# Slot spacing of the sliding-window attention units in the SWA projection and early output-projection plan

A Trainium2 kernel in raw Bass, reviewed for correctness before it was run.

## The reference

~~~python
import jax, jax.numpy as jnp
from jax import lax
import numpy as np
D_MODEL = 2048
BATCH = 1
SEQ = 256
DEPTH = 2
CHUNK = 64
N_MIXERS = 2
N_LAYERS_A = (DEPTH + 1) // 2
N_LAYERS_B = DEPTH // 2
FOX_HEADS = 16
FOX_HEAD_DIM = D_MODEL // FOX_HEADS
FOX_QKV = FOX_HEADS * FOX_HEAD_DIM
FOX_IN = 3 * FOX_QKV + FOX_HEADS
FOX_Q_BLOCK = 128
FOX_FORGET_BIAS = 3.0
SWA_Q_HEADS = 32
SWA_KV_HEADS = 4
SWA_HEAD_DIM = D_MODEL // SWA_Q_HEADS
SWA_Q = SWA_Q_HEADS * SWA_HEAD_DIM
SWA_KV = SWA_KV_HEADS * SWA_HEAD_DIM
SWA_IN = SWA_Q + 2 * SWA_KV
SWA_WINDOW = 128
SWA_WIN_CHUNKS = SWA_WINDOW // CHUNK
ROPE_THETA = 10000.0
D_FF = 11 * D_MODEL // 4
CONV_WIDTH = 3
EPS = 1e-6
kernel_name = "fox_swa_sink_convglu_hybrid"
def rms_norm(x, g):
    xf = x.astype(jnp.float32)
    y = xf * lax.rsqrt(jnp.mean(xf * xf, axis=-1, keepdims=True) + EPS)
    return (y * g.astype(jnp.float32)).astype(x.dtype)
def rope(x, pos):
    d = x.shape[-1]
    half = d // 2
    inv_freq = ROPE_THETA ** (-jnp.arange(half, dtype=jnp.float32) / half)
    ang = pos.astype(jnp.float32)[:, None] * inv_freq[None, :]
    cos = jnp.cos(ang)[:, None, :]
    sin = jnp.sin(ang)[:, None, :]
    xf = x.astype(jnp.float32)
    x1, x2 = xf[..., :half], xf[..., half:]
    return jnp.concatenate([x1 * cos - x2 * sin, x2 * cos + x1 * sin], axis=-1).astype(x.dtype)
def forgetting_attention(q, k, v, log_f):
    b, s, h, d = q.shape
    nqb = s // FOX_Q_BLOCK
    scale = d ** -0.5
    c = jnp.cumsum(log_f, axis=1)
    c_k = c.transpose(0, 2, 1)[:, :, None, :]
    k_pos = jnp.arange(s)
    q_blocks = q.reshape(b, nqb, FOX_Q_BLOCK, h, d).transpose(1, 0, 2, 3, 4)
    c_blocks = c.reshape(b, nqb, FOX_Q_BLOCK, h).transpose(1, 0, 3, 2)
    q_pos = k_pos.reshape(nqb, FOX_Q_BLOCK)
    def one_block(args):
        qi, ci, pi = args
        logits = jnp.einsum('bqhd,bkhd->bhqk', qi, k).astype(jnp.float32) * scale
        logits = logits + (ci[..., None] - c_k)
        causal = pi[:, None] >= k_pos[None, :]
        logits = jnp.where(causal, logits, -jnp.inf)
        p = jax.nn.softmax(logits, axis=-1).astype(v.dtype)
        return jnp.einsum('bhqk,bkhd->bqhd', p, v)
    out = lax.map(one_block, (q_blocks, c_blocks, q_pos))
    return out.transpose(1, 0, 2, 3, 4).reshape(b, s, h, d)
def shift_chunks(xc, n):
    if n == 0:
        return xc
    nc = xc.shape[1]
    return jnp.pad(xc, ((0, 0), (n, 0), (0, 0), (0, 0), (0, 0)))[:, :nc]
def sliding_window_sink_attention(q, k, v, sinks):
    b, s, hq, d = q.shape
    hkv = k.shape[2]
    g = hq // hkv
    nc = s // CHUNK
    scale = d ** -0.5
    qc = q.reshape(b, nc, CHUNK, hkv, g, d)
    kc = k.reshape(b, nc, CHUNK, hkv, d)
    vc = v.reshape(b, nc, CHUNK, hkv, d)
    kw = jnp.concatenate([shift_chunks(kc, n) for n in range(SWA_WIN_CHUNKS - 1, -1, -1)], axis=2)
    vw = jnp.concatenate([shift_chunks(vc, n) for n in range(SWA_WIN_CHUNKS - 1, -1, -1)], axis=2)
    logits = jnp.einsum('bcqkgd,bcjkd->bckgqj', qc, kw).astype(jnp.float32) * scale
    lag = SWA_WIN_CHUNKS - 1 - jnp.arange(SWA_WIN_CHUNKS * CHUNK) // CHUNK
    valid = jnp.arange(nc)[:, None] >= lag[None, :]
    logits = jnp.where(valid[None, :, None, None, None, :], logits, -jnp.inf)
    sink = sinks.astype(jnp.float32).reshape(hkv, g)[None, None, :, :, None, None]
    m = jnp.maximum(jnp.max(logits, axis=-1, keepdims=True), sink)
    p = jnp.exp(logits - m)
    denom = jnp.sum(p, axis=-1, keepdims=True) + jnp.exp(sink - m)
    p = (p / denom).astype(v.dtype)
    out = jnp.einsum('bckgqj,bcjkd->bcqkgd', p, vw)
    return out.reshape(b, s, hq, d)
def fox_mixer(h, w_in, f_bias, q_g, k_g, w_out):
    b, s, _ = h.shape
    proj = h @ w_in
    q, k, v, f = jnp.split(proj, [FOX_QKV, 2 * FOX_QKV, 3 * FOX_QKV], axis=-1)
    q = rms_norm(q.reshape(b, s, FOX_HEADS, FOX_HEAD_DIM), q_g)
    k = rms_norm(k.reshape(b, s, FOX_HEADS, FOX_HEAD_DIM), k_g)
    v = v.reshape(b, s, FOX_HEADS, FOX_HEAD_DIM)
    log_f = jax.nn.log_sigmoid((f + f_bias).astype(jnp.float32))
    o = forgetting_attention(q, k, v, log_f)
    return o.reshape(b, s, FOX_QKV) @ w_out
def swa_mixer(h, w_in, q_g, k_g, sinks, w_out):
    b, s, _ = h.shape
    pos = jnp.arange(s)
    proj = h @ w_in
    q, k, v = jnp.split(proj, [SWA_Q, SWA_Q + SWA_KV], axis=-1)
    q = rope(rms_norm(q.reshape(b, s, SWA_Q_HEADS, SWA_HEAD_DIM), q_g), pos)
    k = rope(rms_norm(k.reshape(b, s, SWA_KV_HEADS, SWA_HEAD_DIM), k_g), pos)
    v = v.reshape(b, s, SWA_KV_HEADS, SWA_HEAD_DIM)
    o = sliding_window_sink_attention(q, k, v, sinks)
    return o.reshape(b, s, SWA_Q) @ w_out
def causal_depthwise_conv(x, w, bias):
    width = w.shape[0]
    s = x.shape[1]
    xp = jnp.pad(x, ((0, 0), (width - 1, 0), (0, 0)))
    y = bias
    for j in range(width):
        y = y + xp[:, j:j + s] * w[j]
    return y
def conv_glu_ffn(h, w_up, conv_w, conv_b, w_down):
    gu = h @ w_up
    gate, up = jnp.split(gu, 2, axis=-1)
    gate = causal_depthwise_conv(gate, conv_w, conv_b)
    return (jax.nn.silu(gate) * up) @ w_down
def setup_inputs(seed: int = 0) -> dict:
    key = jax.random.key(seed)
    ks = jax.random.split(key, 17)
    def normal(k, shape, scale):
        return jax.random.normal(k, shape, jnp.float32) * scale
    out_scale = (2 * DEPTH) ** -0.5
    return {
        "x": normal(ks[0], (BATCH, SEQ, D_MODEL), 1.0),
        "attn_norm": 1.0 + normal(ks[1], (DEPTH, D_MODEL), 0.1),
        "ffn_norm": 1.0 + normal(ks[2], (DEPTH, D_MODEL), 0.1),
        "fox_w_in": normal(ks[3], (N_LAYERS_A, D_MODEL, FOX_IN), D_MODEL ** -0.5),
        "fox_f_bias": FOX_FORGET_BIAS + normal(ks[4], (N_LAYERS_A, FOX_HEADS), 0.5),
        "fox_q_norm": 1.0 + normal(ks[5], (N_LAYERS_A, FOX_HEAD_DIM), 0.1),
        "fox_k_norm": 1.0 + normal(ks[6], (N_LAYERS_A, FOX_HEAD_DIM), 0.1),
        "fox_w_out": normal(ks[7], (N_LAYERS_A, FOX_QKV, D_MODEL), FOX_QKV ** -0.5 * out_scale),
        "swa_w_in": normal(ks[8], (N_LAYERS_B, D_MODEL, SWA_IN), D_MODEL ** -0.5),
        "swa_q_norm": 1.0 + normal(ks[9], (N_LAYERS_B, SWA_HEAD_DIM), 0.1),
        "swa_k_norm": 1.0 + normal(ks[10], (N_LAYERS_B, SWA_HEAD_DIM), 0.1),
        "swa_sinks": normal(ks[11], (N_LAYERS_B, SWA_Q_HEADS), 0.5),
        "swa_w_out": normal(ks[12], (N_LAYERS_B, SWA_Q, D_MODEL), SWA_Q ** -0.5 * out_scale),
        "ffn_w_up": normal(ks[13], (DEPTH, D_MODEL, 2 * D_FF), D_MODEL ** -0.5),
        "ffn_conv_w": normal(ks[14], (DEPTH, CONV_WIDTH, D_FF), CONV_WIDTH ** -0.5),
        "ffn_conv_b": normal(ks[15], (DEPTH, D_FF), 0.02),
        "ffn_w_down": normal(ks[16], (DEPTH, D_FF, D_MODEL), D_FF ** -0.5 * out_scale),
    }
def reference(x, attn_norm, ffn_norm, fox_w_in, fox_f_bias, fox_q_norm, fox_k_norm,
              fox_w_out, swa_w_in, swa_q_norm, swa_k_norm, swa_sinks, swa_w_out,
              ffn_w_up, ffn_conv_w, ffn_conv_b, ffn_w_down):
    for i in range(DEPTH):
        slot = i // N_MIXERS
        h = rms_norm(x, attn_norm[i])
        if i % N_MIXERS == 0:
            x = x + fox_mixer(h, fox_w_in[slot], fox_f_bias[slot], fox_q_norm[slot],
                              fox_k_norm[slot], fox_w_out[slot])
        else:
            x = x + swa_mixer(h, swa_w_in[slot], swa_q_norm[slot], swa_k_norm[slot],
                              swa_sinks[slot], swa_w_out[slot])
        h = rms_norm(x, ffn_norm[i])
        x = x + conv_glu_ffn(h, ffn_w_up[i], ffn_conv_w[i], ffn_conv_b[i], ffn_w_down[i])
    return x
_drawn_inputs = setup_inputs
def setup_inputs(seed=0):
    import zlib
    import numpy as np
    out = dict(_drawn_inputs(seed))
    spreads = {}
    factors = {'fox_q_norm': 3.259,
     'fox_k_norm': 3.726,
     'swa_q_norm': 7.133,
     'swa_k_norm': 7.045,
     'swa_sinks': 8.0,
     'ffn_conv_b': 6.973}
    for name, (base, spread) in spreads.items():
        noise = np.random.default_rng([zlib.crc32(name.encode()), seed]).standard_normal(out[name].shape)
        drawn = base * np.exp(spread * noise) if base else spread * noise
        out[name] = __import__('jax').numpy.asarray(drawn.astype(out[name].dtype))
    for name, factor in factors.items():
        out[name] = (out[name] * factor).astype(out[name].dtype)
    return out
~~~

## The kernel before

This version passed the check below.

Parts that the change does not touch are left out, as marked.

~~~python
from contextlib import ExitStack
import numpy as np
import concourse.bass as bass
from concourse import mybir
F32 = mybir.dt.float32
F32R = mybir.dt.float32r
ACT = mybir.ActivationFunctionType
ALU = mybir.AluOpType
AX_X = mybir.AxisListType.X
P = 128
D = 2048
T = 256
TT = T // P
KT = D // P
FF = 11 * D // 4
FT = FF // P
LAYERS = 2
EPS = 1e-6
FOX_H, FOX_D = 16, 128
FOX_GROUPS = FOX_H // 4
SWA_H, SWA_KV, SWA_D = 32, 4, 64
SWA_GROUPS = SWA_H // 4
CHUNK = 64
NEG = -1e30
RAW = 4
UNIT = 1024
GROUP4 = 8
DOWN_UNITS = FT // 2
UP_GROUPS = FF // 512
OUT_UNITS = KT * D // UNIT
U_FOX = 0
F_AT = 8
U_FOX_OUT = U_FOX + 24 * FOX_GROUPS + 2
U_FFN = [U_FOX_OUT + OUT_UNITS, 0]
U_SWA = U_FFN[0] + 2 * GROUP4 * UP_GROUPS + 4 * DOWN_UNITS
SWA_CHUNKS = 5
U_SWA_OUT = U_SWA + 8 * SWA_CHUNKS
U_FFN[1] = U_SWA_OUT + OUT_UNITS
U_END = U_FFN[1] + 2 * GROUP4 * UP_GROUPS + 4 * DOWN_UNITS
def constant_table():
# ... lines 41 to 50 left out
    parts["sin"] = tokens(np.sin(ang) * np.where(j < half, -1.0, 1.0)[None, :])
    at, cols = {}, 0
    for name, a in parts.items():
        at[name] = (cols, cols + a.shape[1])
        cols += a.shape[1]
    return np.concatenate([a.astype(np.float32) for a in parts.values()], axis=1), at
def trunk(nc, x, attn_norm, ffn_norm, fox_w_in, fox_f_bias, fox_q_norm, fox_k_norm, fox_w_out,
          swa_w_in, swa_q_norm, swa_k_norm, swa_sinks, swa_w_out, ffn_w_up, ffn_conv_w,
# ... lines 59 to 61 left out
    c_rows = nc.dram_tensor("c_rows", (FOX_H, T), F32, kind="Internal").ap()
    with ExitStack() as ctx:
        def sem(name):
            return ctx.enter_context(nc.semaphore(name))
        place = [nc.sbuf_base + (-nc.sbuf_base) % 512]
        def sb(name, shape, dt=F32, at=None):
            size = int(np.prod(shape[1:])) * 4
            size += -size % 32
            if at is None:
                at = place[0]
                place[0] += size
            assert at + size <= nc.sbuf_usable_end, (name, at + size)
            return nc.alloc_sbuf_tensor_at(name, shape, dt, offset=at)
        xk = sb("xk", [P, TT, D])
        hs = sb("hs", [P, KT, 2, T], F32R)
# ... lines 77 to 96 left out
        region = place[0]
        gs = sb("gs", [P, UP_GROUPS, 4, 2, T], F32R, at=region)
        inr = [region]
        place[0] = region + FT * 2 * T * 4
        def rg(name, shape, dt=F32):
# ... lines 102 to 104 left out
            assert inr[0] <= region + FT * 2 * T * 4
            return sb(name, shape, dt, at=inr[0] - size)
        oT = rg("oT", [P, KT, 2, T], F32R)
        own = inr[0]
        qT = rg("qT", [P, 4, T])
        vt = rg("vt", [P, TT, 4 * FOX_D])
        sc = rg("sc", [P, 2, 3 * P])
        pr = rg("pr", [P, 4, 3 * P])
        pT = rg("pT", [P, 4, 3 * P])
        bt = rg("bt", [P, FOX_H, 3, P])
        mask = rg("mask", [P, P])
        nc_k = rg("nc_k", [P, T])
        fz = rg("fz", [P, T])
        fe = rg("fe", [P, T])
        fm = rg("fm", [P, T])
        ones_t = rg("ones_t", [P, T])
        ssh = rg("ssh", [P, TT * 4])
        lnh = rg("lnh", [P, TT * 4])
        rh = rg("rh", [P, TT * 4])
        mx = rg("mx", [P, 4, 2])
        nm = rg("nm", [P, 4, 2])
        ls = rg("ls", [P, 4, 2])
        rl = rg("rl", [P, 4, 2])
        qg = rg("qg", [P, 1])
        kg = rg("kg", [P, 1])
        qg0 = rg("qg0", [P, 1])
        fb = rg("fb", [P, 1])
        qtok = sb("qtok", [P, TT, 4 * FOX_D], at=hf_at)
        kT = sb("kT", [P, 4, T], at=ybuf_at)
        inr[0] = own
        swa_tab = rg("swa_tab", [P, 2, TT, SWA_D])
        rot = rg("rot", [P, 4, TT, SWA_D])
        qw = rg("qw", [P, TT, 8, SWA_D])
        t1 = rg("t1", [P, TT, 8, SWA_D])
        t2 = rg("t2", [P, TT, 8, SWA_D])
        qc = rg("qc", [P, 2, 4, 2, CHUNK])
        ssw = rg("ssw", [P, TT * 8])
        lnw = rg("lnw", [P, TT * 8])
        rw = rg("rw", [P, TT, 8])
        kz = rg("kz", [P, SWA_KV, 2, T])
        vb = rg("vb", [P, 3, SWA_KV, 3 * SWA_D])
        prs = rg("prs", [P, 4, 4, P])
        pTs = rg("pTs", [P, 2, 4, P])
        mxs = rg("mxs", [P, 4, 4])
        nms = rg("nms", [P, 4, 4])
        sds = rg("sds", [P, 4, 4])
        ess = rg("ess", [P, 4, 4])
        lss = rg("lss", [P, 4, 4])
        rls = rg("rls", [P, 4, 4])
        nsk = rg("nsk", [P, SWA_GROUPS, 2])
        gq = sb("gq", [P, SWA_D])
        gk = sb("gk", [P, SWA_D])
        sinks = sb("sinks", [P, SWA_H])
        small = sb("small", [FT, 4 * LAYERS, P], at=ybuf_at)
        grow = sb("grow", [KT, 2 * LAYERS, P], at=hf_at)
        ps = ctx.enter_context(nc.psum_tensor("ps", [P, 8, 512], F32))
        w_land = [sem(f"w_land{s}") for s in range(RAW)]
        x_land = [sem(f"x_land{q}") for q in range(4)]
        i_land = sem("i_land")
        c_land = sem("c_land")
        f_land = sem("f_land")
        s_land = sem("s_land")
        o_land = sem("o_land")
        hi_ready = sem("hi_ready")
        lo_ready = sem("lo_ready")
        unit_done = sem("unit_done")
        v_set = sem("v_set")
        p_tab = sem("p_tab")
        v_tab = sem("v_tab")
        g_land = sem("g_land")
        p_xt = sem("p_xt")
        v_x = sem("v_x")
        a_ss = sem("a_ss")
        v_ss = sem("v_ss")
        p_ss = sem("p_ss")
        a_rln = sem("a_rln")
        a_r = sem("a_r")
        a_rlc = sem("a_rlc")
        a_rc = sem("a_rc")
        a_hh = sem("a_hh")
        v_hl = sem("v_hl")
        a_fz = sem("a_fz")
        v_f = sem("v_f")
        a_f = sem("a_f")
        v_c = sem("v_c")
        f_sq = sem("f_sq")
        f_rd = sem("f_rd")
        f_ln = sem("f_ln")
        f_rk = sem("f_rk")
        f_qn = sem("f_qn")
        f_qt = sem("f_qt")
        f_qe = sem("f_qe")
        f_v = sem("f_v")
        b_land = sem("b_land")
        v_bm = sem("v_bm")
        v_gain = sem("v_gain")
        w_sq = sem("w_sq")
        w_rd = sem("w_rd")
        w_ln = sem("w_ln")
        w_rk = sem("w_rk")
        w_qn = sem("w_qn")
        w_t = sem("w_t")
        w_rope = sem("w_rope")
        w_qt = sem("w_qt")
        w_qe = sem("w_qe")
        v_gq = sem("v_gq")
        v_rot = sem("v_rot")
        g_zero = sem("g_zero")
        a_kz = sem("a_kz")
        a_vw = sem("a_vw")
        v_sink = sem("v_sink")
        s_s = sem("s_s")
        s_mx = sem("s_mx")
        s_nm = sem("s_nm")
        s_sd = sem("s_sd")
        s_ex = sem("s_ex")
        s_l = sem("s_l")
        s_rl = sem("s_rl")
        s_pn = sem("s_pn")
        s_pt = sem("s_pt")
        s_ptc = sem("s_ptc")
        s_pv = sem("s_pv")
        s_oh = sem("s_oh")
        s_ol = sem("s_ol")
        a_v = sem("a_v")
        p_s = sem("p_s")
        v_mx = sem("v_mx")
        v_nm = sem("v_nm")
        v_pn = sem("v_pn")
        a_ex = sem("a_ex")
        v_rl = sem("v_rl")
        p_pt = sem("p_pt")
        a_pt = sem("a_pt")
        p_pv = sem("p_pv")
        a_oh = sem("a_oh")
        v_ol = sem("v_ol")
        a_g = sem("a_g")
        v_gate = sem("v_gate")
        v_gr = sem("v_gr")
        v_yr = sem("v_yr")
        v_tap = sem("v_tap")
        a_silu = sem("a_silu")
        a_u = sem("a_u")
        v_up = sem("v_up")
        v_gu = sem("v_gu")
        a_gh = sem("a_gh")
        v_glo = sem("v_glo")
        p_half = sem("p_half")
        v_out = sem("v_out")
        def rows(w, k0, kk, c0, cc):
            return w[k0 * P:(k0 + kk) * P, c0:c0 + cc].rearrange("(k p) c -> p k c", p=P)
        fox_in, swa_in = fox_w_in[0], swa_w_in[0]
        fox_cols = [0, D, 2 * D]
        F0 = 3 * D + FOX_H - P
        OUT_EARLY = 4
        SWA_OUT_EARLY = 12
        FOX_ORDER = [(g, j) for g in range(4) for j in range(8)]
        SWA_ORDER = [(g, j) for g in (0, 1) for j in range(6)] + [(g, j) for g in (0, 1) for j in (6, 7)] + FOX_ORDER[16:]
        def fox_unit(i):
            return U_FOX + (i if i < F_AT else i + 2)
        def x_after(n, g):
            return 4 * (n - 1) + g + 1
        def fox_plan():
            steps = []
            for p in range(FOX_GROUPS + 1):
                h, a, m = 4 * p, 4 * (p - 1), 2 * p
                new = {7: [("sq", m), ("rd", m), ("ln", m), ("qn", m)],
                       9: [("qt", 2 * m), ("qe", 2 * m)],
                       10: [("qt", 2 * m + 1), ("qe", 2 * m + 1)],
                       15: [("sq", m + 1), ("rd", m + 1), ("ln", m + 1), ("qn", m + 1)],
                       16: [("bm", p)],
                       17: [("qt", 2 * m + 2), ("qe", 2 * m + 2)],
                       18: [("S", h), ("S", h + 1), ("qt", 2 * m + 3), ("qe", 2 * m + 3), ("mx", h), ("mx", h + 1)],
                       19: [("ex", h), ("ex", h + 1)],
                       20: [("S", h + 2), ("S", h + 3), ("pn", h), ("pn", h + 1), ("mx", h + 2), ("mx", h + 3)],
                       21: [("ex", h + 2), ("ex", h + 3)],
                       22: [("PT", h), ("pn", h + 2), ("pn", h + 3)],
                       23: [("PT", h + 1), ("evac_f", p)]}
                old = {0: [("PT", a + 2), ("PV", a), ("oh", a)], 1: [("PT", a + 3), ("PV", a + 1), ("oh", a + 1)],
                       2: [("PV", a + 2), ("oh", a + 2)], 3: [("PV", a + 3), ("oh", a + 3)]}
                first = {0: [("xt", 0, 1), ("prep", 0, 3), ("ss", 0, 2)], 1: [("xt", 0, 2), ("ss", 0, 3)], 3: [("xt", 0, 3)],
                         4: [("tab", 0), ("sum", 0)], 5: [("rcol", 0), ("stats", 0)],
                         7: [("unit", U_FOX + F_AT, "f", 0, 0), ("unit", U_FOX + F_AT + 1, "f", 0, 1)],
                         8: [("gain", 0)], 10: [("f1", 0)], 11: [("f2", 0)], 12: [("send", 0)], 14: [("spread", 0)]}
                for i in range(24 if p < FOX_GROUPS else OUT_EARLY):
                    if p < FOX_GROUPS:
                        steps.append(("unit", fox_unit(24 * p + i), "QKV"[i // 8], p, i % 8))
                        steps += new.get(i, [])
                    else:
                        steps.append(("unit", U_FOX_OUT + i, "o", 0, i))
                    if p == 0:
                        steps += first.get(i, [])
                    else:
                        steps += old.get(i, [])
            return steps
        def swa_plan():
            steps = []
            for slot in range(8 * SWA_CHUNKS + SWA_OUT_EARLY):
                before, after = [], []
                for c in range(1, SWA_CHUNKS):
                    for i in range(4):
                        u, at = 4 * (c - 1) + i, slot - (8 * c + 12 + i)
                        before += {1: [("ex2", u), ("pn2", u)], 4: [("oh2", u)]}.get(at, [])
                        after += {0: [("S2", u)], 2: [("PT2", u)], 3: [("PV2", u)]}.get(at, [])
                chain = {0: [("xt", 2, 3), ("prep", 2, 3)], 1: [("rot", 0)], 2: [("sum", 2)], 4: [("rcol", 2)], 9: [("wv", 0)]}.get(slot, [])
                c, at = divmod(slot - 7, 8)
                if 0 <= c < SWA_CHUNKS:
                    chain += {0: [("wsq", c), ("wrd", c)], 1: [("wln", c), ("wqn", c)], 2: [("wr1", c)], 3: [("wr2", c)],
                              4: [("wqt", c), ("wqe", c)]}.get(at, [])
                steps += [s for kind in ("oh2", "ex2", "pn2") for s in before if s[0] == kind]
                if slot < 8 * SWA_CHUNKS:
                    steps.append(("unit", U_SWA + slot, "W", slot // 8, slot % 8))
                else:
                    n = slot - 8 * SWA_CHUNKS
                    steps.append(("unit", U_SWA_OUT + n, "o") + SWA_ORDER[n])
                steps += [s for kind in ("PV2", "PT2", "S2") for s in after if s[0] == kind]
                steps += chain
            return steps
        def border_steps(units, n, last):
            steps, waiting = [], None
            for u, kind, g, j in units:
                if j == last:
                    steps.append(("res", n, g, u))
                steps.append(("unit", u, kind, g, j))
                if n <= 3 and waiting is not None:
                    steps += [("xt", n, waiting), ("prep", n, waiting)]
                    waiting = None
                if n <= 3 and j == last:
                    steps.append(("ss", n, g))
                    waiting = g
            return steps
        def out_plan(base, first, n):
            order = FOX_ORDER if n == 1 else SWA_ORDER
            return border_steps([(base + i, "o") + order[i] for i in range(first, OUT_UNITS)], n, 7)
        def down_plan(layer):
            base = U_FFN[layer] + 16 * UP_GROUPS
            return border_steps([(base + i, "d", i // DOWN_UNITS, i % DOWN_UNITS) for i in range(4 * DOWN_UNITS)],
                                2 * layer + 2, DOWN_UNITS - 1)
        def head_bank(h):
            return 4 + h % 2
        def unit_bank(u):
            return 4 + u % 2
        def key_start(c):
            return (0, 0, CHUNK, 2 * CHUNK)[c]
        def stats_bank(n):
            return 5 if n == 0 else 7
        def stats_no(n):
            return (1, 2, 0, 3)[n]
        def group_bank(kind, g):
            if kind in "QKV":
                return 2 * ((3 * g + "QKV".index(kind)) % 2)
            if kind == "s":
                return (2, 0, 2, 6)[g]
            return 6 if kind == "o" and g == 3 else 2 * (g % 2)
        def swa_tile(c):
            return 4 if c == 0 else 8
        def xt_banks(n, g):
            return (4, 6, 2, 4)[g] if n == 0 else 4
        def proj_banks(u):
            return 6
        def q_chunks(m):
            return qc[:, m % 2, :, :, :]
        def out_half(u, h):
            c0 = 2 * CHUNK * (u % 2)
            return oT[:, 2 * (u // 2):2 * (u // 2) + 2, h, c0:c0 + 2 * CHUNK].rearrange("p f (c t) -> p f c t", c=2)
        def out_acc(u):
            return ps[:, 7, 0:2 * P].rearrange("p (c f t) -> p f c t", c=2, f=2)
        GAIN = (0, 2, 1, 3)
        block = ctx.enter_context(nc.Block())
        @block.sync
        def _(sp):
            def load(u, src, slot):
                n = src.shape[1]
                if not isinstance(u, int) or u >= RAW:
                    sp.wait_ge(lo_ready, u - RAW + 1)
                sp.dma_start(raw[slot][:, :].rearrange("p (k c) -> p k c", k=n), src)\
                    .then_inc(w_land[slot], 16)
            def fox_load(p, i):
                u = fox_unit(24 * p + i)
                load(u, rows(fox_in, 2 * (i % 8), 2, fox_cols[i // 8] + 512 * p, 512), u % RAW)
            for q, units in enumerate(((0, 1), (2, 3), (4,), (5,))):
                for t in range(TT):
                    c = slice(512 * q, 512 * q + 512)
                    sp.dma_start(xk[:, t, c], x[0, t * P:(t + 1) * P, c]).then_inc(x_land[q], 16)
                for i in units:
                    fox_load(0, i)
            cs = lambda name: consts[:, col[name][0]:col[name][1]]
            for p in range(FOX_GROUPS):
                for j in range(24):
                    if p == 0 and j < 6:
                        continue
                    if p == 0 and j == F_AT:
                        for i in range(2):
                            load(U_FOX + F_AT + i, rows(fox_in, 8 * i, 8, F0, P), (U_FOX + F_AT + i) % RAW)
                        for dst, src in ((mask[:, 0:P], cs("causal")),
                                         (qg0[:, :], fox_q_norm[0].rearrange("(p a) -> p a", a=1)),
                                         (kg[:, :], fox_k_norm[0].rearrange("(p a) -> p a", a=1))):
                            sp.dma_start(dst, src).then_inc(f_land, 16)
                        sp.wait_ge(v_set, 4)
                        sp.dma_start(fb[112:128, :], fox_f_bias[0].rearrange("(p a) -> p a", a=1)).then_inc(f_land, 16)
                    if p == 1 and j == 0:
                        sp.dma_start(gq[:, :], swa_q_norm[0].partition_broadcast(P)).then_inc(s_land, 16)
                        sp.dma_start(gk[:, :], swa_k_norm[0].partition_broadcast(P)).then_inc(s_land, 16)
                        sp.dma_start(sinks[:, :], swa_sinks[0].partition_broadcast(P)).then_inc(s_land, 16)
                    fox_load(p, j)
            for n in range(OUT_UNITS):
                load(U_FOX_OUT + n, rows(fox_w_out[0], 2 * (n % 8), 2, 512 * (n // 8), 512), (U_FOX_OUT + n) % RAW)
            def ffn_loads(layer):
                base = U_FFN[layer]
                with sp.Fori(0, UP_GROUPS) as i:
                    for j in range(16):
                        w = ffn_w_up[layer].rearrange("(k p) (h g c) -> p k h g c", p=P, h=2, c=512)
                        k0 = 2 * (j % 8)
                        load(base + 16 * i + j, w[:, k0:k0 + 2, j // 8, i, :], (base + j) % RAW)
                base += 16 * UP_GROUPS
                with sp.Fori(0, 2) as i:
                    for j in range(2 * DOWN_UNITS):
                        w = ffn_w_down[layer].rearrange("(k p) (i g c) -> p k i g c", p=P, i=2, c=512)
                        k0 = 2 * (j % DOWN_UNITS)
                        load(base + 2 * DOWN_UNITS * i + j, w[:, k0:k0 + 2, i, j // DOWN_UNITS, :],
                             (base + j) % RAW)
            ffn_loads(0)
            sp.wait_ge(unit_done, U_SWA - 8)
            sp.dma_start(swa_tab[:, :, :, :].rearrange("p a t d -> p (a t d)"), consts[:, col["cos"][0]:col["sin"][1]]).then_inc(s_land, 16)
            for n in range(8 * SWA_CHUNKS):
                c0 = 512 * (n // 8 - 1) if n >= 8 else D
                load(U_SWA + n, rows(swa_in, 2 * (n % 8), 2, c0, 512), (U_SWA + n) % RAW)
            for n, (g, j) in enumerate(SWA_ORDER):
                load(U_SWA_OUT + n, rows(swa_w_out[0], 2 * j, 2, 512 * g, 512), (U_SWA_OUT + n) % RAW)
            ffn_loads(1)
            for q in range(4):
                if q < 3:
                    sp.wait_ge(v_x, x_after(4, q))
                for t in range(TT):
                    if q == 3:
                        sp.wait_ge(v_out, t + 1)
                    c = slice(512 * q, 512 * q + 512)
                    sp.dma_start(out[0, t * P:(t + 1) * P, c], xk[:, t, c]).then_inc(o_land, 16)
            sp.wait_ge(o_land, 8 * 16)
        @block.scalar
        def _(act):
            cs = lambda name: consts[:, col[name][0]:col[name][1]]
            act.preload_act_table_set("natural_log_exp_and_others")
            act.dma_start(ident[:, :], cs("ident")).then_inc(i_land, 16)
            for n, g in enumerate((attn_norm, ffn_norm)):
                act.dma_start(grow[:, 2 * n:2 * n + 2, :], g.rearrange("l (k p) -> k l p", p=P)).then_inc(g_land, 16)
            for l in range(LAYERS):
                act.dma_start(small[:, 4 * l:4 * l + 3, :],
                              ffn_conv_w[l].rearrange("j (f p) -> f j p", p=P)).then_inc(c_land, 16)
                act.dma_start(small[:, 4 * l + 3, :], ffn_conv_b[l].rearrange("(f p) -> f p", p=P)).then_inc(c_land, 16)
            def conv_hi(u, slot):
                act.wait_ge(w_land[slot], 16 * (u // RAW + 1))
                if u >= RAW:
                    act.wait_ge(unit_done, u - RAW + 1)
                act.activation(whi[slot][:, :], raw[slot][:, :], ACT.Copy).then_inc(hi_ready, 1)
            def conv_hi_loop(first, step, i, j):
                u0 = first + j
                act.wait_ge(w_land[u0 % RAW], (step // RAW * 16) * i + 16 * (u0 // RAW + 1))
                act.wait_ge(unit_done, step * i + (u0 - RAW + 1))
                act.activation(whi[u0 % RAW][:, :], raw[u0 % RAW][:, :], ACT.Copy).then_inc(hi_ready, 1)
            def square_x(n, g):
                c = slice(512 * g, 512 * g + 512)
                if n:
                    act.wait_ge(v_x, x_after(n, g))
                else:
                    act.wait_ge(x_land[g], TT * 16)
                if 4 * n + g:
                    act.wait_ge(a_ss, 4 * n + g)
                if n == 1:
                    act.wait_ge(f_rd, 2 * FOX_GROUPS)
                for t in range(TT):
                    last = act.activation(sqj[:, t, :], xk[:, t, c], ACT.Square, accum_out=ssp[:, t, g:g + 1])
                last.then_inc(a_ss, 1)
            def prep(n, g):
                for q in range(4):
                    k = 4 * g + q
                    if q % 2 == 0:
                        act.wait_ge(p_xt, 8 * n + k // 2 + 1)
                    act.activation(hs[:, k, 0, :], ps[:, xt_banks(n, g) + q // 2, T * (q % 2):T * (q % 2) + T], ACT.Copy,
                                   scale=gains[:, GAIN[n], k:k + 1]).then_inc(a_hh, 1)
            def stats(n):
                b = stats_bank(n)
                act.wait_ge(p_ss, stats_no(n))
                act.activation(rln[:, :], ps[:, b, 0:T], ACT.Ln, bias=eps[:, 0:1], scale=1.0 / D).then_inc(a_rln, 1)
                act.wait_ge(a_rln, stats_no(n))
                act.activation(rbc[:, :], rln[:, :], ACT.Exp, scale=-0.5).then_inc(a_r, 1)
            def step(s):
                kind, n = s[0], s[1]
                if kind == "unit":
                    if n + RAW < U_END:
                        conv_hi(n + RAW, (n + RAW) % RAW)
                elif kind == "ss":
                    square_x(n, s[2])
                elif kind == "prep":
                    prep(n, s[2])
                elif kind == "stats":
                    stats(n)
                elif kind == "rcol":
                    act.wait_ge(v_ss, n + 1)
                    act.activation(rlc[:, :], ssum[:, :], ACT.Ln, bias=eps[:, 0:1], scale=1.0 / D).then_inc(a_rlc, 1)
                    act.wait_ge(a_rlc, n // 2 + 1)
                    act.activation(rcol[:, :], rlc[:, :], ACT.Exp, scale=-0.5).then_inc(a_rc, 1)
# ... lines 507 to 542 left out
                elif kind == "qe":
# ... lines 544 to 546 left out
                    if p:
                        act.wait_ge(p_s, 4 * p)
                    act.activation((kT if m % 2 else qT)[:, 2 * e:2 * e + 2, :], ps[:, 7, :].rearrange("p (h t) -> p h t", h=2),
                                   ACT.Copy, scale=(kg if m % 2 else qg)[:, 0:1]).then_inc(f_qe, 1)
                elif kind == "evac_f":
                    act.wait_ge(unit_done, fox_unit(24 * n + 23) + 1)
# ... lines 553 to 577 left out
                elif kind == "wqe":
                    act.wait_ge(w_qt, n + 1)
                    if n == 0:
# ... lines 581 to 586 left out
                        last.then_inc(a_kz, 1)
                    else:
                        for g in (2 * n - 2, 2 * n - 1):
                            if g >= 2:
# ... lines 591 to 623 left out
                elif kind == "ex2":
# ... lines 625 to 629 left out
                    for e in range(4):
                        keys = CHUNK if n % 2 == 0 and e < 2 else P
                        act.activation(prs[:, r, e, 0:keys], ps[:, b, e * P:e * P + keys], ACT.Exp,
                                       bias=nms[:, r, e:e + 1], accum_out=lss[:, r, e:e + 1])
# ... lines 634 to 699 left out
        def _(dve):
# ... lines 701 to 714 left out
            def residual(n, g, u):
                b = group_bank(("o", "d", "s", "d")[n - 1], g)
                c = slice(512 * g, 512 * g + 512)
                if n == 4 and g == 3:
                    for t in range(TT):
                        dve.wait_ge(p_half if t == 0 else unit_done, 1 if t == 0 else u + 1)
                        tt(xk[:, t, c], xk[:, t, c], ps[:, b + t, :], ALU.add).then_inc(v_out, 1)
                else:
                    dve.wait_ge(unit_done, u + 1)
                    tt(xk[:, :, c], xk[:, :, c], ps[:, b:b + 2, :], ALU.add).then_inc(v_x, 1)
# ... lines 725 to 732 left out
            def step(s):
# ... lines 734 to 832 left out
                elif kind == "wr1":
                    h, half, i = swa_tile(n), SWA_D // 2, 2 if n else 0
                    dve.wait_ge(w_qn, n + 1)
                    dve.wait_ge(v_rot, 2)
# ... lines 837 to 892 left out
            def ffn(layer):
                base, it0 = U_FFN[layer], UP_GROUPS * layer
                rms4 = rbc[:, None, :].to_broadcast([P, 4, T])
                def up_group(i, first):
                    for j in range(16):
# ... lines 898 to 910 left out
                        if 7 <= j < 10:
# ... lines 912 to 914 left out
                            for f in range(4):
                                c = lambda m: taps[:, m, i, f:f + 1]
                                if w == 0:
                                    last = dve.tensor_scalar(ybuf[:, f, :], gbuf[:, f, 0:T], c(0), c(3), ALU.mult, ALU.add)
                                else:
                                    last = dve.scalar_tensor_tensor(ybuf[:, f, :], gbuf[:, f, w:w + T], c(w),
                                                                    ybuf[:, f, :], ALU.mult, ALU.add)
# ... lines 922 to 961 left out
        def _(pe):
# ... lines 963 to 972 left out
            def token_unit(s):
                _, u, kind, g, j = s
                slot, b, ends = u % RAW, group_bank("s" if kind == "o" and u >= U_SWA else kind, g), FT if kind == "d" else KT
                src = lambda k: {"o": oT, "d": gs}.get(kind, hs)[:, k, :, :] if kind != "d" else gs[:, k // 4, k % 4, :, :]
                if j == 0:
                    free_group(s)
                for k in (2 * j, 2 * j + 1):
# ... lines 980 to 989 left out
                    elif kind == "d" and g == 0:
                        pe.wait_ge(v_glo, UP_GROUPS * (0 if u < U_SWA else 1) + k // 4 + 2)
                if u == U_END - 1:
                    pe.wait_ge(lo_ready, u + 1)
                    for t in range(TT):
                        for kj in range(2):
# ... lines 996 to 998 left out
                            last = mm_x(slot, wlo, kj, src(k), 0, t, b, False, kj == 1)
                        last.then_inc(unit_done if t else p_half, 1)
                    return
                pe.wait_ge(hi_ready, u + 1)
# ... lines 1003 to 1013 left out
            def free_group(s):
                _, u, kind, g, j = s
                n = 1 if u < U_FFN[0] else 2 if u < U_SWA else 3 if u < U_FFN[1] else 4
                if kind in "QKV":
                    c = 3 * g + "QKV".index(kind) - 2
# ... lines 1019 to 1028 left out
                if n == 3:
                    if g < 3:
                        pe.wait_ge(*((w_qe, 6), (w_qe, 8), (v_x, x_after(3, 0)))[g])
                    else:
                        pe.wait_ge(s_ptc, KT)
                        pe.wait_ge(s_ol, KT)
# ... lines 1035 to 1047 left out
            def transposes(n, g):
                if n:
                    pe.wait_ge(v_x, x_after(n, g))
                    pe.wait_ge(v_hl, KT * n + 4 * g - (4 if g == 0 else 0))
                    if n == 2 and g == 0:
                        pe.wait_ge(v_up, UP_GROUPS + 1)
                else:
                    pe.wait_ge(x_land[g], TT * 16)
                    if g == 2:
# ... lines 1057 to 1078 left out
            def step(s):
# ... lines 1080 to 1120 left out
                elif kind == "PT":
                    pe.wait_ge(v_pn, n + 1)
                    if n > 0:
                        pe.wait_ge(a_pt, n)
                    else:
                        pe.wait_ge(v_f, 1)
                    for a in range(3):
# ... lines 1128 to 1138 left out
                elif kind == "S2":
# ... lines 1140 to 1145 left out
                    for i in range(2):
                        c = 2 * (n % 2) + i
                        k0 = key_start(c)
                        if c:
                            keys = kz[:, g // 2, :, k0:k0 + P]
                            o = ps[:, b, i * T:i * T + T].rearrange("p (a k) -> p a k", a=2)
                        else:
                            keys = kz[:, g // 2, :, None, 0:CHUNK].to_broadcast([P, 2, 2, CHUNK])
                            o = ps[:, b, 0:T].rearrange("p (a r k) -> p a r k", a=2, r=2)
# ... lines 1155 to 1228 left out
_INS = ["x", "attn_norm", "ffn_norm", "fox_w_in", "fox_f_bias", "fox_q_norm", "fox_k_norm", "fox_w_out",
        "swa_w_in", "swa_q_norm", "swa_k_norm", "swa_sinks", "swa_w_out", "ffn_w_up", "ffn_conv_w",
        "ffn_conv_b", "ffn_w_down"]
def kernel(**inputs):
# ... lines 1233 to 1236 left out
    for name in _INS:
        a = np.ascontiguousarray(inputs[name])
        arrays[f"in_{name}"] = a
        args.append(nc.dram_tensor(f"in_{name}", a.shape, mybir.dt.from_np(a.dtype), kind="ExternalInput").ap())
    args.append(nc.dram_tensor("out_x", (1, T, D), F32, kind="ExternalOutput").ap())
# ... lines 1242 to 1245 left out
~~~

## The change

The second layer's attention runs as 16 units, interleaved with the weight units of the QKV projection and the first 12 units of the output projection. The change spreads the four units of each of the first three query chunks over eight slots instead of four, so that scores, softmax, transposes and PV mix more evenly with the projection matmuls. The last chunk keeps one unit per slot, because only the 12 early output units follow it. Each unit's pipeline is unchanged: S2, then ex2/pn2 one slot later, PT2 two, PV2 three and oh2 four.

~~~diff
--- before.py
+++ after.py
@@ -302,9 +302,9 @@
             for slot in range(8 * SWA_CHUNKS + SWA_OUT_EARLY):
                 before, after = [], []
                 for c in range(1, SWA_CHUNKS):
                     for i in range(4):
-                        u, at = 4 * (c - 1) + i, slot - (8 * c + 12 + i)
+                        u, at = 4 * (c - 1) + i, slot - (8 * c + 12 + (2 * i if c < SWA_CHUNKS - 1 else i))
                         before += {1: [("ex2", u), ("pn2", u)], 4: [("oh2", u)]}.get(at, [])
                         after += {0: [("S2", u)], 2: [("PT2", u)], 3: [("PV2", u)]}.get(at, [])
                 chain = {0: [("xt", 2, 3), ("prep", 2, 3)], 1: [("rot", 0)], 2: [("sum", 2)], 4: [("rcol", 2)], 9: [("wv", 0)]}.get(slot, [])
                 c, at = divmod(slot - 7, 8)
~~~

## The check

The check is the build for the chip, then a run in the instruction-level simulator with its race detector on. The run must end, and the outputs must be finite and agree with the reference within bounds. The ways it can end:

A. it passes
B. a data race: two accesses to the same memory (SBUF, PSUM or DRAM) that nothing orders, a PSUM bank conflict among them
C. a semaphore race: a wait that different increments can meet, or an increment or clear that is not ordered with a wait and can change what the wait sees
D. deadlock or hang: instructions wait on each other for ever, whether the build finds the cycle, the simulator stops, or the run times out
E. NaN or inf turns up in an output or on the way
F. wrong values: finite, but they differ from the reference by more than the check allows
G. a read of memory that was never written or still holds another tile's data, or an access out of bounds
H. the build refuses the kernel: no space, an operand or instruction that the hardware rules do not allow, or a check of the builder such as low-precision accumulation
I. the chip stops the program with an error

## The review, before the run

**Slots.** With `SWA_CHUNKS = 5`, the start slots change as follows.

| c | units | before | after |
|---|---|---|---|
| 1 | 0–3 | 20, 21, 22, 23 | 20, 22, 24, 26 |
| 2 | 4–7 | 28, 29, 30, 31 | 28, 30, 32, 34 |
| 3 | 8–11 | 36, 37, 38, 39 | 36, 38, 40, 42 |
| 4 | 12–15 | 44, 45, 46, 47 | 44, 45, 46, 47 |

The plan has 40 + 12 = 52 slots. Unit 15 reaches oh2 at slot 51, so no step is dropped. Unit order is preserved, so per-unit counts still advance in sequence.

**qc reuse.** `q_chunks(m)` has two buffers. The `wqe` of chunk c+1 (slot 8c+19) overwrites those read by chunk c's S2. Chunk c's last S2 is now at slot 8c+18, one slot earlier. A wait on those score matmuls can still be met. Safe, but only one slot apart.

**PSUM.** Scores use banks 4/5 (`unit_bank`) and PV uses bank 7 (`out_acc`). "W" groups use banks 0–3. The `free_group` waits `(w_qe, 6), (w_qe, 8)` before "s" groups 0 and 1 indicate that the query transposes reuse the W banks, so moving PT2/PV2 past `wqt` should add no clash. `w_qe` reaches 8 at slot 43, and "s" group 1 starts at slot 46.

**Rotating buffers.** `prs` has four slots and `pTs` has two. Wider spacing reduces overlap inside a chunk. Within a slot the order PV2, PT2, S2 stays legal.

**oT into the output projection: least trust.** Output unit n sits at slot 40+n. `SWA_ORDER` begins (0,0)…(0,5), so slot 45 holds (g=0, j=5). `for k in (2 * j, 2 * j + 1)` makes it read `oT` k = 10 and 11, over both token tiles.

`out_half(u, h)` writes `oT[:, 2 * (u // 2):2 * (u // 2) + 2, ...]`, with tokens chosen by `u % 2`. Planes 10 and 11 therefore come from attention units 10 and 11, and unit 11 supplies tokens 128–255.

- **Before:** unit 11 starts at slot 39, with PV2 at 42 and oh2 at 43. The output unit at 45 follows both.
- **After:** unit 11 starts at 36 + 6 = 42. PT2 comes after the unit of slot 44, PV2 after the unit of slot 45, and oh2 before the unit of slot 46.

`swa_plan` appends `("unit", U_SWA_OUT + n, "o")` before the `after` list. In PE program order, output unit j=5 therefore precedes PV2(11), which produces its input. The wait in `token_unit` is in omitted lines. The earlier version passed with the race detector on, so the PE must wait on the oT-ready counts (`s_oh`/`s_ol`), which need 12 units finished. The final bank guard `pe.wait_ge(s_ol, KT)` shows that `s_ol` counts one per unit.

At slot 45 at most 11 units can have finished. The twelfth needs PV2(11), queued behind the waiting matmul on the same PE stream. PE waits on oh2(11), and oh2(11) waits on PE.

ACT cannot break the cycle. At the unit step it runs `conv_hi(n + RAW, ...)`, which waits on `unit_done` for that same output unit, and oh2(11) comes later in its list. The weight loads then stop as well.

The neighbour j=4 at slot 44 needs units 8 and 9. Unit 9 starts at 38, with PV2 at 41 and oh2 at 42, so it is fine. Only j=5 is overtaken, by one slot. Tighter spacing for c=3 as well, or starting the output units later, would avoid it.

**Other outcomes.** If the wait were looser than the data need, the PE would read `oT` unordered, giving a race or stale values. That conflicts with the previous clean run. Shapes, dtypes and arithmetic are untouched, and nothing new is allocated.

Chances: A 4%, B 3%, C 1%, D 89%, E 0.5%, F 1%, G 1%, H 0.4%, I 0.1%.
Forecast: D.

## The result

The version deadlocked.

~~~text
DeadlockException: Deadlock detected!
simulate(): machine quiescent with 9 timeline(s) still parked — deadlock:
  core 0 I-1011: parked on SemWait { wait: SyncWait { sync_type: semaphore, id: 114, ant_name: Some("lo_ready"), wait_mode: sem_ge_imm, wait_value: Some(444), wait_reg: None }, receive_overhead_ns: 0 }
  core 0 I-11294: parked on SemWait { wait: SyncWait { sync_type: semaphore, id: 173, ant_name: Some("s_ol"), wait_mode: sem_ge_imm, wait_value: Some(12), wait_reg: None }, receive_overhead_ns: 12 }
  core 0 I-13830: parked on SemWait { wait: SyncWait { sync_type: semaphore, id: 96, ant_name: Some("barrier_Pool_Activation_PE_DVE_SP_gather"), wait_mode: sem_ge_imm, wait_value: Some(4), wait_reg: None }, receive_overhead_ns: 8 }
  core 0 I-3262: parked on SemWait { wait: SyncWait { sync_type: semaphore, id: 115, ant_name: Some("unit_done"), wait_mode: sem_ge_imm, wait_value: Some(440), wait_reg: None }, receive_overhead_ns: 8 }
  core 0 I-3264: parked on DeviceAcquire { device: Engine { engine: Activation, component: WAIT_STAGE }, role: OTHER, parts: DeviceParts { mask: 65535, mode: 0 } }
  core 0 I-3267: parked on DeviceAcquire { device: Engine { engine: Activation, component: WAIT_STAGE }, role: OTHER, parts: DeviceParts { mask: 65535, mode: 0 } }
  core 0 I-5413: parked on SemWait { wait: SyncWait { sync_type: semaphore, id: 113, ant_name: Some("hi_ready"), wait_mode: sem_ge_imm, wait_value: Some(444), wait_reg: None }, receive_overhead_ns: 7 }
  core 0 I-5415: parked on DeviceAcquire { device: Engine { engine: DVE, component: WAIT_STAGE }, role: OTHER, parts: DeviceParts { mask: 65535, mode: 0 } }
  core 0 I-5417: parked on DeviceAcquire { device: Engine { engine: DVE, component: WAIT_STAGE }, role: OTHER, parts: DeviceParts { mask: 65535, mode: 0 } }
  Core 0: PE waits for DVE, DVE waits for ACT, ACT waits for PE.
  The program has branches, so an instruction said to be still to come may never run.
  Core 0: PE is stuck at I-11294 (EventSemaphore, just before kernel.py:971): s_ol (Sem173) is 11 and must be >= 12. DVE I-5422 (TensorTensor, kernel.py:892) would add 1, but comes 5 instructions after I-5413, where DVE is stuck; 4 more instructions would add to it.
  Core 0: DVE is stuck at I-5413 (TensorTensor, kernel.py:709): hi_ready (Sem113) is 443 and must be >= 444. ACT I-3262 (Activation, kernel.py:459) would add 1, but ACT is stuck at it; 142 more instructions would add to it.
[cut]
~~~

## The repair

A later version passed the same check. Against the failing version:

~~~diff
--- before.py
+++ after.py
@@ -253,19 +253,19 @@
         v_out = sem("v_out")
         def rows(w, k0, kk, c0, cc):
             return w[k0 * P:(k0 + kk) * P, c0:c0 + cc].rearrange("(k p) c -> p k c", p=P)
         fox_in, swa_in = fox_w_in[0], swa_w_in[0]
         fox_cols = [0, D, 2 * D]
         F0 = 3 * D + FOX_H - P
         OUT_EARLY = 4
         SWA_OUT_EARLY = 12
         FOX_ORDER = [(g, j) for g in range(4) for j in range(8)]
-        SWA_ORDER = [(g, j) for g in (0, 1) for j in range(6)] + [(g, j) for g in (0, 1) for j in (6, 7)] + FOX_ORDER[16:]
+        SWA_ORDER = [(g, j) for js in ((0, 1, 2, 3, 4), (5,), (6, 7)) for g in (0, 1) for j in js] + FOX_ORDER[16:]
         def fox_unit(i):
             return U_FOX + (i if i < F_AT else i + 2)
         def x_after(n, g):
             return 4 * (n - 1) + g + 1
         def fox_plan():
             steps = []
             for p in range(FOX_GROUPS + 1):
                 h, a, m = 4 * p, 4 * (p - 1), 2 * p
                 new = {7: [("sq", m), ("rd", m), ("ln", m), ("qn", m)],
~~~

## Why

**The fault.** The changed line moves the start slots of attention units 8 to 11 (c=3) from 36, 37, 38, 39 to 36, 38, 40, 42. `SWA_ORDER` was left as it was, so output units (0,0) to (0,5) still take slots 40 to 45.

Slot 45 holds j=5. It reads `oT` planes 10 and 11 through `for k in (2 * j, 2 * j + 1)`. `out_half(u, h)` has attention unit 11 write tokens 128 to 255 of those planes. With unit 11 starting at 42, `{0: [("S2", u)], 2: [("PT2", u)], 3: [("PV2", u)]}` puts PV2(11) after the unit of slot 45, and oh2(11) comes before the unit of slot 46. The old start of 39 put oh2(11) at slot 43. The limit is a start of 41, and 42 is one slot past it.

**The numbers.**
- `U_SWA` = 130 + 176 + 88 = 394 and `U_SWA_OUT` = 434, so slot 45 is unit 439.
- `s_ol` is 11 and must reach 12. One add is named and four more remain, which makes 16, one per attention unit.
- ACT waits for `unit_done` 440, the completion of unit 439. This is `conv_hi(443)`: `u - RAW + 1` = 440.
- DVE waits for `hi_ready` 444, the conversion of unit 443.
- SP waits for `lo_ready` 444, which is its load of unit 447.

**Code order.** Three engines stop in the step of unit 439.
- PE: the `s_ol` wait comes before the end of unit 439, and so before its `unit_done` increment.
- ACT: `conv_hi(443)` waits on that increment. Its `hi_ready` increment comes after the wait.
- DVE: the `hi_ready` wait is at I-5413. The twelfth `s_ol` increment, I-5422, comes 5 instructions later.

So PE waits for DVE, DVE for ACT, and ACT for PE, as the tool says. By the plan PE also blocks itself: PV2(11), which produces the data for the twelfth `s_ol`, lies behind the waiting output unit in PE's own stream. The message as shown, which is cut, does not print this second cycle.

**The repair.** It changes only `SWA_ORDER`. The early units become (0,0–4) at slots 40–44, (1,0–4) at 45–49, (0,5) at 50 and (1,5) at 51. Both j=5 units now come after oh2(11) at slot 46. The j=4 units need attention units 8 and 9, and oh2(9) falls at slot 42.

This is a cure. No wait is removed or loosened; the consumer is moved behind its producer. The widened spacing stays, so that spacing is sound with a matching order.

The rest of the code agrees with the new order.
- The sync loader enumerates the same `SWA_ORDER`, so the weights follow the units.
- The first 12 entries are the same set as before, so `out_plan` still starts with (0,6).
- Group 1 now opens at slot 45 instead of 46. Its guard `(w_qe, 8)` is met by the `wqe` step of slot 43.

The `conv_hi` wait and the `s_ol` wait are links of the cycle but not faults.

**Not settled.** The lines that issue the `s_ol` wait, DVE's weight conversion and the DVE half of oh2 are left out above, so DVE's place in the step of unit 439 is inferred from `hi_ready` 444. That the wait belongs to j=5 rests on the count of 12 and on `unit_done` 440. Setting c=3 back to one unit per slot should also work, since it restores start 39; not run.

## On a chip

The fault would hang a chip too: the waits form a cycle in the program, and the Trainium skill's "Debugging Trainium Hangs" gives an unsatisfiable set of semaphore waits as a cause of hangs, seen as an execution timeout. This rests on that page and on the order of the steps in the code; no chip run is shown.

## The review in hindsight

The review named the fault and its letter. The deciding step was to set the new slots beside the consumer's slots: "slot 45 holds (g=0, j=5). … it read `oT` k = 10 and 11", against "36 + 6 = 42. PT2 comes after the unit of slot 44, PV2 after the unit of slot 45, and oh2 before the unit of slot 46". It then used the order of appends in `swa_plan` to place PV2(11) behind the output unit on PE.

The wait itself was out of sight. The review inferred a count of 12 from the clean earlier run and from `pe.wait_ge(s_ol, KT)`. The tool's `s_ol (Sem173) is 11 and must be >= 12` bears that out.

It also saw that ACT stalls in `conv_hi` on `unit_done`. The one link it did not spell out is DVE, which stops on `hi_ready` before its own half of oh2(11). The tool's cycle runs through that link, but the cycle through PV2(11) and oh2(11) is enough for the verdict.

Its cautions about `qc`, the PSUM banks and the rotating buffers were rightly left as low risks. The repair keeps the new spacing and passes the check.

## What to carry to other kernels

When a change shifts producer steps in a hand-interleaved schedule, list for each consumer the slot where its last producer finishes, and compare it with the consumer's slot on the same in-order engine. A correct wait becomes a deadlock as soon as the producer's step falls behind the waiting step in that engine's stream. Follow the look-ahead work of the other engines as well: here ACT's weight conversion waited on the stalled unit, and DVE behind it held the missing increment.
